# A change to a kernel

A Trainium2 kernel in raw Bass. Each change is traced through the code before it is run; then its result is given, and at the end why.

## The inputs

From the reference program:

~~~python
D_MODEL = 1024
BATCH = 1
SEQ = 2048
DEPTH = 2
DEC_BATCH = 8
DEC_SEQ = 1
PAST_LEN = 2048
PAGE_SIZE = 128
N_A = DEPTH // 2
N_B = DEPTH - N_A
N_HEADS = 16
HEAD_DIM = 64
N_KV = 2
GROUP = N_HEADS // N_KV
D_MAIN = N_HEADS * HEAD_DIM
D_RNN = D_MAIN
N_BLOCKS = 16
BLOCK_W = D_RNN // N_BLOCKS
CONV_W = 4
LRU_C = 8.0
WINDOW = 128
ROPE_THETA = 10000.0
N_MEM = 256
MEM_HEADS = 4
MEM_HD = 128
D_MEMW = MEM_HEADS * MEM_HD
D_IN = 2 * D_MAIN + 2 * D_MEMW
D_CAT = D_MAIN + D_MEMW
EPS = 1e-6
NEG = -1e30
kernel_name = "hawk_yoco_swa_sink_memxattn_step"
_drawn_inputs = setup_inputs
def setup_inputs(seed: int = 0) -> dict:
    key = jax.random.key(seed)
    ks = jax.random.split(key, 25)
    nrm = jax.random.normal
    a0 = jax.random.uniform(ks[20], (N_A, D_RNN), minval=0.9, maxval=0.999)
    return {
        'x_prompt': nrm(ks[0], (BATCH, SEQ, D_MODEL), jnp.float32),
        'x_sample': nrm(ks[1], (DEC_BATCH, DEC_SEQ, D_MODEL), jnp.float32),
        'cache_mem_k': nrm(ks[2], (DEPTH, DEC_BATCH, N_MEM, MEM_HEADS, MEM_HD), jnp.float32),
        'cache_mem_v': nrm(ks[3], (DEPTH, DEC_BATCH, N_MEM, MEM_HEADS, MEM_HD), jnp.float32),
        'state_lru_h': 0.5 * nrm(ks[4], (N_A, DEC_BATCH, D_RNN), jnp.float32),
        'state_conv': nrm(ks[5], (N_A, DEC_BATCH, CONV_W - 1, D_RNN), jnp.float32),
        'cache_win_k': nrm(ks[6], (DEC_BATCH, WINDOW, N_KV, HEAD_DIM), jnp.float32),
        'cache_win_v': nrm(ks[7], (DEC_BATCH, WINDOW, N_KV, HEAD_DIM), jnp.float32),
        'mem_prompt': nrm(ks[8], (BATCH, N_MEM, D_MODEL), jnp.float32),
        'norm_g': 1.0 + 0.05 * nrm(ks[9], (DEPTH, D_MODEL), jnp.float32),
        'w_in': nrm(ks[10], (DEPTH, D_MODEL, D_IN), jnp.float32) * D_MODEL ** -0.5,
        'w_out': nrm(ks[11], (DEPTH, D_CAT, D_MODEL), jnp.float32) * D_CAT ** -0.5,
        'mem_norm_g': 1.0 + 0.05 * nrm(ks[12], (DEPTH, D_MODEL), jnp.float32),
        'w_mem_kv': nrm(ks[13], (DEPTH, D_MODEL, 2 * D_MEMW), jnp.float32) * D_MODEL ** -0.5,
        'conv_w': nrm(ks[14], (N_A, CONV_W, D_RNN), jnp.float32) * CONV_W ** -0.5,
        'conv_b': 0.02 * nrm(ks[15], (N_A, D_RNN), jnp.float32),
        'lru_wa': nrm(ks[16], (N_A, N_BLOCKS, BLOCK_W, BLOCK_W), jnp.float32) * BLOCK_W ** -0.5,
        'lru_ba': 0.1 * nrm(ks[17], (N_A, D_RNN), jnp.float32),
        'lru_wx': nrm(ks[18], (N_A, N_BLOCKS, BLOCK_W, BLOCK_W), jnp.float32) * BLOCK_W ** -0.5,
        'lru_bx': 0.1 * nrm(ks[19], (N_A, D_RNN), jnp.float32),
        'lru_lambda': jnp.log(a0) - jnp.log1p(-a0),
        'kv_norm_g': 1.0 + 0.05 * nrm(ks[21], (D_MODEL,), jnp.float32),
        'w_kv': nrm(ks[22], (D_MODEL, 2 * N_KV * HEAD_DIM), jnp.float32) * D_MODEL ** -0.5,
        'sinks': 0.5 * nrm(ks[23], (N_B, N_HEADS), jnp.float32),
        'final_g': 1.0 + 0.05 * nrm(ks[24], (D_MODEL,), jnp.float32),
    }
def setup_inputs(seed=0):
    import zlib
    import numpy as np
    out = dict(_drawn_inputs(seed))
    spreads = {}
    factors = {}
    for name, (base, spread) in spreads.items():
        noise = np.random.default_rng([zlib.crc32(name.encode()), seed]).standard_normal(out[name].shape)
        drawn = base * np.exp(spread * noise) if base else spread * noise
        out[name] = __import__('jax').numpy.asarray(drawn.astype(out[name].dtype))
    for name, factor in factors.items():
        out[name] = (out[name] * factor).astype(out[name].dtype)
    return out
~~~

## The kernel

This version passes the check below. Parts that the changes do not touch are left out, as marked.

~~~python
import numpy as np
import concourse.bass as bass
from concourse import mybir
from contextlib import ExitStack
F32 = mybir.dt.float32
F32R = mybir.dt.float32r
ALU = mybir.AluOpType
ACT = mybir.ActivationFunctionType
AX_X = mybir.AxisListType.X
D = 1024
KT = D // 128
T = 2048
TT = T // 128
NS = 8
TA = T + NS
CH = 512
NCH = T // CH
DIN = 3072
DMEM = 512
CAT = 1536
NI = CAT // 128
NMH = 4
M = 256
HD = 64
# ... lines 25 to 28 left out
MEM_SCALE = 128 ** -0.5
SWA_SCALE = HD ** -0.5
R_CW, R_CB, R_BA, R_BX, R_LAM, R_G, R_KVG, R_MG, R_ST, R_H0, NR = 0, 4, 5, 6, 7, 8, 10, 11, 13, 37, 45
# ... lines 32 to 36 left out
    def link(self, ins):
        ins.then_inc(self.sem, 1)
        self.n += 1
        self.eng.wait_ge(self.sem, self.base + self.n)
# ... lines 41 to 56 left out
        self.prm = fixed("prm", [128, KT, NR])
        self.dvp = fixed("dvp", [128, KT, 4])
# ... lines 59 to 69 left out
        self.out_t = fixed("out_t", [128, KT, 20])
        self.lru_par = fixed("lru_par", [128, 4])
# ... lines 72 to 107 left out
def start(nc, m, sem, A, outs):
    ld, ids, pr_tr, prm, soft, exp_r = (sem("su_" + s) for s in ("ld", "ids", "tr", "prm", "soft", "exp"))
    mm_ld, mm_ss, mm_x, mm_tr, mm_raw, mm_hh, mm_hl = (sem("mm_" + s) for s in ("ld", "ss", "x", "tr", "raw", "hh", "hl"))
    mk_ld, mk_kt = ([sem(f"mk_{n}{p}") for p in range(2)] for n in ("ld", "kt"))
    mk_hi, mk_lo, mk_done, mk_ev, mk_nt, mk_na, mk_nst, mk_st = (sem("mk_" + s) for s in ("hi", "lo", "done", "ev", "nt", "na", "nst", "st"))
# ... lines 113 to 125 left out
    kmt, vm = m.at("kmt0", [128, NMH, M], V0 + 40992), m.at("vm0", [128, 2, DMEM], V0 + 45088)
# ... lines 127 to 129 left out
    st = m.stat
# ... lines 131 to 347 left out
    def tensor(pe):
# ... lines 349 to 398 left out
        pe.wait_ge(prm, 1)
# ... lines 400 to 408 left out
    return dict(exponential=exponential, sync=sync, sync_end=sync_end, pool=pool, scalar=scalar, vector=vector, softplus=softplus, tensor=tensor,
                x_ss=x_ss, x_rt=x_rt, x_y=x_y, x_tr=x_tr, mk_hi=mk_hi, mk_lo=mk_lo, mk_nt=mk_nt, mk_na=mk_na, soft=soft, prm=prm, ld=ld, x_lo=x_lo, mk_done=mk_done, mk_ev=mk_ev, mk_st=mk_st, mk_nst=mk_nst, mk_kt=mk_kt,
                kmt=kmt, vm=vm, n_ld=len(srcs) + 1 + NS)
def items(nc, m, sem, l, A, st, prior=None):
    P = f"it{l}_"
    names = ("w_hi w_lo b_done g_done b_free g_free kv_ld s_done m_ready e_done p_ready t_done pta_ready "
             "ptv_ready o_done z_ready gz_free n_done n_free zeros").split()
    names += ("ach uc_ready ri_done q2_ready sq_ready a_ready" if l == 0 else
              "cs_ld q_ready d_ready es_done x_cur kc_ld k_ready v_tr v_ready wk_t wk_r wk_out").split()
    B = {n: 0 for n in names}
    if l == 0:
        S = {n: sem(P + n) for n in names}
        loaded, row_stored = ([sem(f"{P}{n}{p}") for p in range(2)] for n in ("w_loaded", "row_stored"))
        stored = [sem(f"{P}stored{p}") for p in range(4)]
    else:
        S = {n: prior["S"][n] if n in prior["S"] else st[n] if n in st else sem(P + n) for n in names}
        loaded, row_stored, stored = prior["loaded"], prior["row_stored"], prior["stored"]
# ... lines 426 to 432 stand in the diff
    after = lambda n, count: (S[n], B[n] + count)
    bd_ld = [sem(P + f"bd_ld{p}") for p in range(2)] if l == 0 else None
    PB, PG, S0, S1, S2, S3, T0, T1 = m.bank
    s_prev, s_cur = (m.psum[:, 2:6, :].rearrange("p b (t a k) -> p (b t) a k", a=2, k=128)[:, :, a, :] for a in range(2))
    V0 = m.V0
    buf = lambda name, shape, off, dt=F32: m.at(P + name, shape, V0 + off, dt)
# ... lines 439 to 448 stand in the diff
    else:
        kT, kV = buf("kT", [128, (TT + 1) * 128], 12288), buf("kV", [128, TT + 1, 128], 12288 + (TT + 1) * 512)
        qT, vh = buf("qT", [128, CH], 29696), [buf(f"vh{i}", [128, 2, 128], 31744 + 1024 * i) for i in range(2)]
        Pm, PTm = buf("Pm", [128, 4, M], 33792), buf("PTm", [128, 2, CH], 37888)
        kmt, vm = buf("kmt", [128, NMH, M], 41984), buf("vm", [128, 2, DMEM], 46080)
        kraw, krot, kcs, vT, wk = buf("kraw", [128, CH], 33792), buf("krot", [128, CH], 35840), buf("kcs", [128, 2, CH], 37888), gh, buf("wk", [128, 128], 35840)
        qraw, cs, qf = buf("qraw", [128, CH], 29696), buf("cs", [128, 2, CH], 44032), [buf(f"qf{i}", [128, CH], 48128 + 2048 * i) for i in range(2)]
        X, PTs = buf("X", [128, 8, W], 39936), buf("PTs", [128, 2, 2, CH], 31744)
# ... lines 457 to 460 left out
    row_bank = {"kv": S3, "mem": S3, "main": S3 if l == 0 else T1}
    NP = (NI - NMH) // 2
    NW = NI + l
    first = {"kv": 0, "mem": l, "main": l + NMH}
    G = NMH * NCH
    def item(kind, i, p):
        return 2 * i + p + first[kind]
    def proj(kind, i, p, c):
        return NCH * item(kind, i, p) + c
    def chunk(kind, i, p, c):
        return NCH * (item(kind, i, p) - l) + c
    def before(i, p, c, n=1):
# ... lines 473 to 475 left out
        return None if i == 0 else (i - 1, (q + 8) // 4, (q + 8) % 4)
    def load_w(s, w):
        s.dma_start(m.w_raw[w % 2][:, :, :], A["w_items"][l][w]).then_inc(loaded[w % 2], 16)
# ... lines 479 to 485 stand in the diff
    def weights_act(act, w, ks=range(KT)):
        act.wait_ge(loaded[w % 2], loaded_0 + 16 * (w // 2 + 1))
        for k in ks:
            nc.scalar.activation(m.w_hi[w % 2][:, k, :], m.w_raw[w % 2][:, k, :], ACT.Copy,
                                 scale=m.prm[:, k, gain(w):gain(w) + 1]).then_inc(S["w_hi"], 1)
    def weights_low(v, w, ks=range(KT)):
        for k in ks:
            v.wait_ge(S["w_hi"], B["w_hi"] + KT * w + k + 1)
            nc.vector.scalar_tensor_tensor(m.w_lo[w % 2][:, k, :], m.w_raw[w % 2][:, k, :], m.prm[:, k, gain(w):gain(w) + 1],
                                           m.w_hi[w % 2][:, k, :].bitcast(F32), ALU.mult, ALU.subtract).then_inc(S["w_lo"], 1)
    def project(pe, kind, i, p, b, c, ready=None):
        ps, w = (PB, PG)[b], item(kind, i, p)
        pe.wait_ge(*after("b_free" if b == 0 else "g_free", proj(kind, i, p, c) + 1))
        for k in range(KT):
            if ready and b == 0:
                ready(pe, c, k)
            if b == 0 and c == 0:
                pe.wait_ge(S["w_lo"], B["w_lo"] + KT * w + k + 1)
            a, al = (x[w % 2][:, k, 128 * b:128 * b + 128] for x in (m.w_hi, m.w_lo))
            x, xl = m.hi[c][:, k, :], m.lo[c][:, k, :]
            for q, (s_, r_) in enumerate(((a, x), (a, xl), (al, x))):
                last = nc.tensor.matmul(ps, s_, r_, start=(k == 0 and q == 0), stop=(k == KT - 1 and q == 2))
        last.then_inc(S["b_done" if b == 0 else "g_done"], 1)
    def project_samples(pe, kind, i, p):
        ps, w = row_bank[kind], item(kind, i, p)
        if w == 0:
            pe.wait_ge(*st["xs_ready"])
        pe.wait_ge(S["n_free"], B["n_free"] + w + 1)
        for k in range(KT):
            for t in (m.w_hi, m.w_lo):
                last = nc.tensor.matmul(ps[0:2 * NS, 0:256], m.xs[:, k, :], t[w % 2][:, k, :],
                                        start=(k == 0 and t is m.w_hi), stop=(k == KT - 1 and t is m.w_lo))
        last.then_inc(S["n_done"], 1)
    def evac_samples(act, kind, i, p):
        w = item(kind, i, p)
        if w >= 2:
            act.wait_ge(row_stored[w % 2], row_stored_0 + 16 * (w // 2))
        act.wait_ge(S["n_done"], B["n_done"] + w + 1)
        nc.scalar.activation(row[w % 2][:, :], row_bank[kind][0:2 * NS, 0:256], ACT.Copy).then_inc(S["n_free"], 1)
    def store_samples(s, kind, i, p):
        w = item(kind, i, p)
        s.wait_ge(S["n_free"], B["n_free"] + w + 2)
        s.dma_start(m.srow_d[:, 256 * w:256 * w + 256], row[w % 2][:, :]).then_inc(row_stored[w % 2], 16)
    def evac_gate(act, kind, i, p, c):
        act.wait_ge(S["g_done"], B["g_done"] + proj(kind, i, p, c) + 1)
        act.wait_ge(S["gz_free"], B["gz_free"] + chunk(kind, i, p, c) + 1)
        nc.scalar.activation(gh[:, :], PG, ACT.Copy, scale=0.5)
        nc.scalar.activation(gth[:, :], PG, ACT.Tanh, scale=0.5).then_inc(S["g_free"], 1)
    def evac_branch(act, kind, i, p, c, dst, scale=1.0):
        act.wait_ge(S["b_done"], B["b_done"] + proj(kind, i, p, c) + 1)
        nc.scalar.activation(dst, PB, ACT.Copy, scale=scale).then_inc(S["b_free"], 1)
    def gate_product(v, kind, i, p, c):
        g = chunk(kind, i, p, c)
        v.wait_ge(S["g_free"], B["g_free"] + proj(kind, i, p, c) + 2)
        if g >= NG:
            v.wait_ge(stored[g % NG], stored_0[g % NG] + 16 * (g // NG))
        nc.vector.scalar_tensor_tensor(gz[g % NG][:, :], gth[:, :], 1.0, gh[:, :], ALU.add, ALU.mult).then_inc(S["gz_free"], 1)
# ... lines 543 to 546 left out
    def store_z(s, kind, i, p, c):
        g = chunk(kind, i, p, c)
        s.wait_ge(S["z_ready"], B["z_ready"] + g + 1)
        s.dma_start(m.z_d[item(kind, i, p) - l, :, c * CH:(c + 1) * CH], gz[g % NG][:, :]).then_inc(stored[g % NG], 16)
    def z_stored(s, g):
        s.wait_ge(stored[g % NG], stored_0[g % NG] + 16 * (g // NG + 1))
    def mem_flip(pe, i, p, c):
        pe.wait_ge(S["p_ready"], B["p_ready"] + chunk("mem", i, p, c) + 1)
# ... lines 555 to 574 left out
    def mem_exp(act, i, p, c):
        act.wait_ge(S["m_ready"], B["m_ready"] + chunk("mem", i, p, c) + 1)
        for t in range(4):
            nc.scalar.activation(Pm[:, t, :], (S0, S1)[t // 2][:, (t % 2) * M:(t % 2 + 1) * M], ACT.Exp,
                                 bias=negm[:, t:t + 1], scale=MEM_SCALE, accum_out=rs[:, t:t + 1]).then_inc(S["e_done"], 1)
    def mem_flip_act(act, i, p, c):
        act.wait_ge(S["t_done"], B["t_done"] + chunk("mem", i, p, c) + 1)
        nc.scalar.activation(PTm[:, 0, :], T0, ACT.Copy).then_inc(S["pta_ready"], 1)
# ... lines 583 to 591 left out
    def mem_norm(v, chn, i, p, c):
        v.wait_ge(S["e_done"], B["e_done"] + 4 * (chunk("mem", i, p, c) + 1))
# ... lines 594 to 596 left out
        r.then_inc(S["p_ready"], 1)
# ... lines 598 to 637 left out
    def mem_dve(v, chn):
        for q, (i, p, c) in enumerate(MEM):
            if c == 0:
                if q == 0:
                    v.wait_ge(*((st["mk_ev"], 8) if l == 0 else after("kv_ld", 32)))
                nc.vector.tensor_copy(vh[p][:, :, :], vm[:, :, (2 * i + p) * 128:(2 * i + p + 1) * 128])
            if q:
                mem_head(v, chn, q - 1)
            if c in (2, 3):
                weights_low(v, item("mem", i, p) + 1, halves[c - 2])
    def mem_sp(s):
        for q, (i, p, c) in enumerate(MEM):
            if c == 0:
                w = item("mem", i, p)
                if w >= 1:
                    s.wait_ge(S["n_done"], B["n_done"] + w)
                    load_w(s, w + 1)
            if q >= 2:
                store_z(s, "mem", *MEM[q - 2])
# ... lines 657 to 755 stand in the diff
                        s.wait_ge(S["ri_done"], B["ri_done"] + q)
                    load_bd(s, i + p, 1 - p)
# ... lines 758 to 769 stand in the diff
            pe.wait_ge(S["v_ready"], B["v_ready"] + c)
        for t in range(4):
            last = nc.tensor.transpose(T0[:, t * 128:(t + 1) * 128], vT[:, t * 128:(t + 1) * 128], m.ident[:, :])
        last.then_inc(S["v_tr"], 1)
    def kv_pe(pe, ready, free):
        for c in range(NCH):
            project(pe, "kv", 0, 0, 0, c, ready)
            free(pe, c)
            project(pe, "kv", 0, 0, 1, c)
            if c:
                kv_flip(pe, c - 1)
        project_samples(pe, "kv", 0, 0)
    def kv_end_pe(pe):
        kv_flip(pe, NCH - 1)
        pe.wait_ge(S["k_ready"], B["k_ready"] + NCH)
        nc.tensor.transpose(T1[:, 0:128], kT[:, TT * 128:(TT + 1) * 128], m.ident[:, :]).then_inc(S["wk_t"], 1)
    def kv_act(act, behind):
        for c in range(NCH):
# ... lines 788 to 793 left out
            nc.scalar.activation(vT[:, :], PG, ACT.Copy).then_inc(S["g_free"], 1)
# ... lines 795 to 800 left out
    def kv_values(act, c):
        act.wait_ge(S["v_tr"], B["v_tr"] + c + 1)
        nc.scalar.activation(kV[:, 4 * c + 1:4 * c + 5, :], T0.rearrange("p (t e) -> p t e", t=4), ACT.Copy).then_inc(S["v_ready"], 1)
    def kv_end_act(act):
        kv_values(act, NCH - 1)
        act.wait_ge(S["wk_t"], B["wk_t"] + 1)
        nc.scalar.activation(wk[:, :], T1[:, 0:128], ACT.Copy).then_inc(S["wk_r"], 1)
    def kv_dve(v, chn):
        for c in range(NCH):
            v.wait_ge(S["b_free"], B["b_free"] + c + 2)
# ... lines 811 to 814 left out
            nc.vector.tensor_tensor(kT[:, 128 + c * CH:128 + (c + 1) * CH], kraw[:, :], krot[:, :], ALU.add).then_inc(S["k_ready"], 1)
            if c in (2, 3):
                weights_low(v, 1, halves[c - 2])
    def kv_sp(s, outs):
        for c in range(NCH):
            if c:
                s.wait_ge(S["k_ready"], B["k_ready"] + c)
            s.dma_start(kcs[:, :, :], A["rope"][:, :, c * CH:(c + 1) * CH]).then_inc(S["kc_ld"], 16)
# ... lines 823 to 825 left out
        s.dma_start(outs["wv_p"][0].rearrange("w g d -> w (g d)"), kV[:, TT, :]).then_inc(S["wk_out"], 16)
    NQ = NCH * 2 * NP
    ipc = lambda q: (q // 8, q // 4 % 2, q % 4)
    def swa_flip(pe, q):
        pe.wait_ge(S["p_ready"], B["p_ready"] + G + q + 1)
        if q:
            pe.wait_ge(S["z_ready"], B["z_ready"] + G + q)
        if q % 4 == 2:
            pe.wait_ge(S["n_free"], B["n_free"] + NMH + 1 + q // 4 + 2)
# ... lines 835 to 838 left out
    def swa_scores(pe, q):
        c = q % NCH
        pe.wait_ge(S["q_ready"], B["q_ready"] + q + 1)
        if q:
            pe.wait_ge(S["m_ready"], B["m_ready"] + G + q)
        else:
            pe.wait_ge(S["z_ready"], B["z_ready"] + G)
            pe.wait_ge(S["n_free"], B["n_free"] + NMH + 2)
            pe.wait_ge(S["zeros"], B["zeros"] + 2)
# ... lines 848 to 941 left out
    def swa_max(v, chn, q):
# ... lines 943 to 949 left out
        if c == 0:
            halves = X[:, :, :].rearrange("p (h t) k -> p h t k", h=2)
# ... lines 952 to 960 left out
        v.wait_ge(S["m_ready"], B["m_ready"] + G + q + 1)
        nc.vector.tensor_tensor(es.rearrange("p (h t) -> p h t", h=2), negm.rearrange("p (h t) -> p h t", h=2),
                                bc(sk[p], 4), ALU.add).then_inc(S["d_ready"], 1)
    def swa_norm(v, chn, q):
        v.wait_ge(S["e_done"], B["e_done"] + NCH * NMH * 4 + q + 1)
# ... lines 966 to 968 left out
        nc.vector.tensor_tensor(X[:, :, :], X[:, :, :], bc(rinv, 128), ALU.mult).then_inc(S["p_ready"], 1)
    def swa_result(v, q):
        v.wait_ge(S["o_done"], B["o_done"] + G + q + 1)
# ... lines 972 to 993 left out
    def swa_sp(s, ahead):
        def table(q):
            if q:
                s.wait_ge(S["q_ready"], B["q_ready"] + q)
            else:
                s.wait_ge(S["s_done"], B["s_done"] + G)
                s.wait_ge(S["m_ready"], B["m_ready"] + G)
            s.dma_start(cs[:, :, :], A["rope"][:, :, q % 4 * CH:(q % 4 + 1) * CH]).then_inc(S["cs_ld"], 16)
        for q in range(NQ + 2):
# ... lines 1003 to 1013 left out
            if q >= 2:
                store_z(s, "main", *ipc(q - 2))
            if q < NQ and q % 4 == 3:
                store_samples(s, "main", *ipc(q)[:2])
    def free_banks(act):
        for n in ("b_free", "g_free", "n_free"):
# ... lines 1020 to 1025 left out
    def rows_all_stored(s):
        for p in range(2):
            s.wait_ge(row_stored[p], row_stored_0 + 16 * ((NW + 1 - p) // 2))
    return dict(S=S, after=after, z_all_stored=z_all_stored, rows_all_stored=rows_all_stored, G=G, NG=NG, NQ=NQ, NW=NW, PB=PB, PG=PG, loaded=loaded, stored=stored, row_stored=row_stored, load_w=load_w, z_stored=z_stored,
                weights_low=weights_low, weights_act=weights_act, free_banks=free_banks, free_gate=free_gate,
                mem_pe=mem_pe, mem_act=mem_act, mem_dve=mem_dve, mem_sp=mem_sp,
# ... lines 1032 to 1038 stand in the diff
    signals = {n: sem(P + n) for n in names} if l == 0 else prior["signals"]
    rows_ld, rows_tr, rows_ev, k_ld, v_ld, qd_zero, qd_r, sc_d, mx_r, ex_d, pr_r, pt_d, pt_e, pv_d, zs_r = (signals[n] for n in names)
    one, all_, n1, nz = 16 * l, 16 * NS * l, l, 3 * l
    N = NMH * NS
    V, H = m.V0 + 50176, m.V0 + (16384 if l == 0 else 32768)
# ... lines 1044 to 1047 left out
    kb = [m.at(P + f"k{b}", [128, NMH, M], places[b]) for b in range(NS)]
# ... lines 1049 to 1051 left out
    pr = m.at(P + "pr", [N, M], V + 1024)
    gz = m.at(P + "gz", [128, NI, NS], V + 2048)
    st = m.at(P + "st", [128, 16], V + 2432)
# ... lines 1055 to 1057 left out
    if l == 0:
# ... lines 1059 to 1061 left out
        uc, t1, thr, thi, ea, et, m1, a2, q2, h = (a(s, k) for k, s in enumerate(("uc", "t1", "thr", "thi", "ea", "et", "m1", "a2", "q2", "h")))
        bd = m.at(P + "bd", [128, KT, 2, 64], m.V0 + 46080)
# ... lines 1064 to 1079 left out
    def sp(s, step):
        if step == 0:
            it["rows_all_stored"](s)
            s.wait_ge(*it["after"]("z_ready", NI * NCH))
# ... lines 1084 to 1087 left out
            if l == 0:
                for q, w in enumerate(("lru_wa", "lru_wx")):
                    for r in range(2):
                        s.dma_start(bd[64 * r:64 * r + 64, :, q, :], A[w][0].rearrange("(k r) c d -> r c k d", r=2)[r]).then_inc(gate_ld, 16)
                s.dma_start(outs["conv_s"][0, :, 0:2, :], A["state_conv"][0, :, 1:3, :]).then_inc(st_out, 16)
            else:
                s.dma_start(kw[:, :, 0:W - 1], A["cache_win_k"][:, :, 1:W]).then_inc(win_ld, 16)
                s.dma_start(vw[0:W - 1, :, :], A["cache_win_v"][:, 1:W].rearrange("b w g d -> w b (g d)")).then_inc(win_ld, 16)
                s.dma_start(cs[:, :], A["rope"][:, :, T], allow_slow_non_contiguous=True).then_inc(win_cs, 16)
# ... lines 1097 to 1307 left out
def output(nc, m, sem, l, A, outs, it, sm, prior=None):
    P = f"op{l}_"
    V0 = m.V0
    after, NW = it["after"], it["NW"]
    names = "whi wlo zhi zlo mmd xn ss yn".split()
    if l == 0:
        w_ld, z_ld, x_ld, sx = ([sem(f"{P}{n}{i}") for i in range(k)] for n, k in (("w_ld", 3), ("z_ld", 2), ("x_ld", 3), ("sx", 3)))
        signals = {n: sem(P + n) for n in names}
    else:
        w_ld, z_ld, x_ld, sx, signals = (prior[n] for n in ("w_ld", "z_ld", "x_ld", "sx", "signals"))
    whi, wlo, zhi, zlo, mmd, xn, ss, yn = (signals[n] for n in names)
    nw, nt, na = NI * l, TT * l, (TT + 1) * l
# ... lines 1320 to 1332 left out
    st = m.stat
# ... lines 1334 to 1346 left out
    def load_w(s, g):
        s.wait_ge(*after("g_done", NCH * (NW - 1) + g + 1))
        s.dma_start(m.wo_raw[:, 4 * g:4 * g + 4, :], A["w_out"][l, 4 * g:4 * g + 4].rearrange("k p n -> p k n")).then_inc(w_ld[g], 16)
    def weights_act(act, g):
        act.wait_ge(w_ld[g], w_0 + 16)
        for k in range(4 * g, 4 * g + 4):
            nc.scalar.activation(m.wo_hi[:, k, :], m.wo_raw[:, k, :], ACT.Copy).then_inc(whi, 1)
    def weights_pool(g):
        for k in range(NI):
            g.wait_ge(whi, nw + k + 1)
            g.tensor_tensor(m.wo_lo[:, k, :], m.wo_raw[:, k, :], m.wo_hi[:, k, :].bitcast(F32), ALU.subtract).then_inc(wlo, 1)
    def load_z(s, t):
        if t % 4 == 0:
            it["z_stored"](s, NCH * (NI - 1) + t // 4)
        if t < 2:
            s.wait_ge(*after("n_done", NW - 1 + t))
        else:
            s.wait_ge(mmd, 2 * na + 2 * (t - 1))
        s.dma_start(m.z_raw[slot(t)][:, :, :], m.z_d[:, :, t * 128:(t + 1) * 128].rearrange("k p t -> p k t")).then_inc(z_ld[t % 2], 16)
    def load_x(s, t):
        if l == 1 and t < 2:
            s.wait_ge(*after("g_done", NCH * NW))
        if nth(t):
            before = tiles_at(place(t))[nth(t) - 1]
            s.wait_ge(yn, na + before + 1)
            if l == 0:
                s.wait_ge(sx[place(t)], t_0 + 16 * nth(t))
        s.dma_start(x_of(t)[0:rows(t), :], xsrc(t)).then_inc(x_ld[place(t)], 16)
    def split_act(act, t):
        act.wait_ge(z_ld[t % 2], t_0 + 16 * (t // 2 + 1))
        if t >= 2:
            act.wait_ge(mmd, 2 * na + 2 * (t - 1))
        nc.scalar.activation(m.z_hi[slot(t)][:, :, :], m.z_raw[slot(t)][:, :, :], ACT.Copy).then_inc(zhi, 1)
    def split_dve(v, t):
        v.wait_ge(zhi, nt + t + 1)
        nc.vector.tensor_tensor(m.z_lo[slot(t)][:, :, :], m.z_raw[slot(t)][:, :, :], m.z_hi[slot(t)][:, :, :].bitcast(F32), ALU.subtract).then_inc(zlo, 1)
# ... lines 1383 to 1405 stand in the diff
            s.dma_start(fg[:, :], A["final_g"].unsqueeze(0).broadcast_to([128, D])).then_inc(fgl, 16)
        for t in range(TT + 1):
            step(sm["sp"], s, t)
            if l == 0:
                s.wait_ge(xn, 2 * na + 2 * (t + 1))
                s.dma_start(xdst(t), x_of(t)[0:rows(t), :]).then_inc(sx[place(t)], 16)
# ... lines 1412 to 1415 left out
            if l == 1:
                s.wait_ge(yn, na + t + 1)
                s.dma_start(xdst(t), y_of(t)[0:rows(t), :]).then_inc(sx[t % 2], 16)
            finish(s, t)
    def stored(s):
        for i in range(3 if l == 0 else 2):
            s.wait_ge(sx[i], t_0 + 16 * len(tiles_at(i)))
    def flipped(act, u):
        act.wait_ge(tr, u + 1)
        if u == 0:
            act.wait_ge(*after("z_ready", NI * NCH))
# ... lines 1427 to 1438 left out
    def chunk_act(act, c):
        act.wait_ge(*((used, c + 1) if c < 2 else (mmd, 2 * TT + 2)))
        if c == 3:
            act.wait_ge(sp_lop, 4)
        for j in range(4):
            nc.scalar.activation(m.hi[c][:, 2 * j:2 * j + 2, :], m.hn[c][:, 2 * j:2 * j + 2, :], ACT.Copy).then_inc(sp_hi, 1)
    def chunk_low(g, tensor_tensor, c, done):
        for j in range(4):
            g.wait_ge(sp_hi, 4 * c + j + 1)
            e = slice(2 * j, 2 * j + 2)
            tensor_tensor(m.lo[c][:, e, :], m.hn[c][:, e, :], m.hi[c][:, e, :].bitcast(F32), ALU.subtract).then_inc(done, 1)
# ... lines 1450 to 1452 left out
    def scalar(act, last):
        for t in range(TT + 1):
# ... lines 1455 to 1464 left out
            act.wait_ge(xn, 2 * na + 2 * (t + 1))
# ... lines 1466 to 1468 left out
            elif t >= 2:
                act.wait_ge(sx[p], t_0 + 16 * (t // 2))
            nc.scalar.activation(y_of(t)[0:n, :], x_of(t)[0:n, :], ACT.Square, accum_out=st[0:n, p:p + 1]).then_inc(ss, 1)
            act.wait_ge(ss, 2 * na + 2 * t + 1)
            nc.scalar.activation(st[0:n, 2 + p:3 + p], st[0:n, p:p + 1], ACT.Sqrt, bias=m.eps[0:n, :], scale=1.0 / D).then_inc(ss, 1)
            step(sm["act"], act, t)
    def vector(v, c, last):
        for t in range(TT + 1):
# ... lines 1477 to 1484 left out
            for h in range(2):
                v.wait_ge(mmd, 2 * na + 2 * t + h + 1)
                x = x_of(t)[0:n, h * 512:(h + 1) * 512]
                nc.vector.tensor_tensor(x, x, bank(t, h)[0:n, :], ALU.add).then_inc(xn, 1)
            v.wait_ge(ss, 2 * na + 2 * t + 2)
            v.wait_ge(xn, 2 * na + 2 * t + 2)
            c.link(nc.vector.reciprocal(st[0:n, 4 + p:5 + p], st[0:n, 2 + p:3 + p]))
            if l == 0:
                nc.vector.tensor_scalar(y_of(t)[0:n, :], x_of(t)[0:n, :], st[0:n, 4 + p:5 + p], None, ALU.mult).then_inc(yn, 1)
            else:
                if t == 0:
                    v.wait_ge(fgl, 16)
                nc.vector.scalar_tensor_tensor(y_of(t)[0:n, :], x_of(t)[0:n, :], st[0:n, 4 + p:5 + p], fg[0:n, :], ALU.mult, ALU.mult).then_inc(yn, 1)
# ... lines 1498 to 1506 left out
    def flip(pe, u):
        pe.wait_ge(yn, na + u + 1)
        if u >= 1:
            pe.wait_ge(hev, u)
        else:
            pe.wait_ge(*after("n_free", NW + 1))
# ... lines 1513 to 1517 left out
    def product(t, h, k, first, end):
        n = rows(t)
        a, b = (z[slot(t)][:, k, :] for z in (m.z_hi, m.z_lo)) if t < TT else (z[:, k, :] for z in (sm["zs_hi"], sm["zs_lo"]))
        wh, wl = (w[:, k, h * 512:(h + 1) * 512] for w in (m.wo_hi, m.wo_lo))
# ... lines 1522 to 1548 stand in the diff
            if FIRST <= t <= LAST:
                sm["pe"](pe, t - FIRST)
        if l == 1:
            return
        pe.wait_ge(sm["zs_r"], sm["zs_0"] + 3)
        for k in range(NI):
            for h in range(2):
                last = product(TT, h, k, k == 0, k == NI - 1)
                if k == NI - 1:
                    last.then_inc(mmd, 1)
            if k % 4 == 3 and k < NI - 1:
                last.then_inc(used, 1)
# ... lines 1561 to 1567 stand in the diff
    return made
def build(nc, A, outs):
    with ExitStack() as ctx:
        m = Mem(nc, ctx)
        sem = lambda name: nc.alloc_semaphore(name=name)
        A["mem_v"] = outs["mem_v"]
        st = start(nc, m, sem, A, outs)
        st.update(soft_n=23, xs_ready=(st["x_lo"], TT + 1))
        it0 = items(nc, m, sem, 0, A, st)
        sm0 = samples(nc, m, sem, 0, A, outs, it0)
        op0 = output(nc, m, sem, 0, A, outs, it0, sm0)
        again = dict(k_ready="x_y", v_tr="x_tr", v_ready="x_rt", x_cur="x_ss", wk_t="mk_nt", wk_r="mk_na", es_done="mk_hi", d_ready="mk_lo")
        ended = dict(x_y=TT + 1, x_tr=TT + 1, x_rt=TT + 1, x_ss=TT + 1, mk_nt=4, mk_na=4, mk_hi=8, mk_lo=8)
        it1 = items(nc, m, sem, 1, A, dict({n: st[o] for n, o in again.items()}, ended={n: ended[o] for n, o in again.items()},
                                           xs_ready=(op0["xs_lo"], 1)), it0)
# ... lines 1583 to 1585 left out
        def between_layers_sp(s, t):
            if t == 8:
                for p in range(2):
                    s.wait_ge(st["mk_kt"][p], 16)
                s.wait_ge(st["mk_st"], 16 * 4)
                s.dma_start(it1["kmt"][:, :, :].rearrange("p h m -> p (h m)"), m.kmt_d).then_inc(it1["S"]["kv_ld"], 16)
                s.dma_start(it1["vm"][:, :, :], A["mem_v"][1, 0].rearrange("(t p) h d -> p t (h d)", p=128)).then_inc(it1["S"]["kv_ld"], 16)
            if t in (TT - 2, TT - 1):
                s.wait_ge(op0["mmd"], 2 * (t + 1))
                s.wait_ge(op0["yn"], t + 1)
                s.wait_ge(op0["sx"][t % 2], 16 * (TT // 2))
                it1["load_w"](s, t - (TT - 2))
        with nc.Block() as block:
            @block.sync
            def _(s):
                st["sync"](s)
                s.wait_ge(st["mk_done"], 7)
                it0["load_w"](s, 0)
                st["sync_end"](s)
                s.wait_ge(st["mk_done"], 8)
                it0["load_w"](s, 1)
                it0["mem_sp"](s)
                it0["lru_sp"](s, op0["ahead_sp"])
                op0["sync"](s, between_layers_sp)
                op0["stored"](s)
                s.wait_ge(op0["yn"], TT + 1)
# ... lines 1612 to 1614 left out
                op1["sync"](s, lambda s, t: None)
                op1["stored"](s)
                s.wait_ge(st["mk_nst"], 16 * 4)
# ... lines 1618 to 1632 stand in the diff
                op0["chunk_low"](g, g.tensor_tensor, 3, op0["sp_lop"])
                kT, kV = it1["zeroed"]
                g.wait_ge(op0["sp_lo"], 8)
                g.memset(kT[:, 0:128], 0.0).then_inc(it1["S"]["zeros"], 1)
                g.memset(kV[:, 0, :], 0.0).then_inc(it1["S"]["zeros"], 1)
# ... lines 1638 to 1640 left out
            def _(act):
                it0["free_banks"](act)
                st["scalar"](act)
                it0["weights_act"](act, 0)
                st["exponential"](act)
                it0["mem_act"](act)
                it0["lru_act"](act, op0["ahead_act"])
                def last(act):
                    it1["weights_act"](act, 0)
# ... lines 1650 to 1673 left out
            def _(pe):
# ... lines 1675 to 1679 left out
                it0["mem_pe"](pe, chunk_ready)
                it0["lru_pe"](pe)
                op0["tensor"](pe, 0)
                def next_ready(pe, c, k):
                    if c == 0 and k == 0:
                        pe.wait_ge(op0["xn"], 2 * (TT - 1))
                    op0["chunk_ready"](pe, c, k)
                it1["kv_pe"](pe, next_ready, lambda pe, c: op0["flip"](pe, TT) if c == 0 else None)
# ... lines 1688 to 1695 stand in the diff
_INS = ["x_prompt", "x_sample", "cache_mem_k", "cache_mem_v", "state_lru_h", "state_conv", "cache_win_k", "cache_win_v",
        "mem_prompt", "norm_g", "w_out", "mem_norm_g", "w_mem_kv", "conv_w", "conv_b", "lru_wa", "lru_ba",
        "lru_wx", "lru_bx", "lru_lambda", "kv_norm_g", "sinks", "final_g"]
_OUTS = [("y_p", (1, T, D)), ("y_s", (NS, 1, D)), ("mem_k", (2, 1, M, NMH, 128)), ("mem_v", (2, 1, M, NMH, 128)),
         ("lru_p", (1, 1, D)), ("conv_p", (1, 1, 3, D)), ("wk_p", (1, W, 2, HD)), ("wv_p", (1, W, 2, HD)),
         ("lru_s", (1, NS, D)), ("conv_s", (1, NS, 3, D)), ("wk_s", (128, NS, W)), ("wv_s", (NS, W, 2, HD))]
def rope_table():
    half = HD // 2
    inv = (np.float32(10000.0) ** (-np.arange(half, dtype=np.float32) / np.float32(half))).astype(np.float32)
    pos = np.concatenate([np.arange(T), np.full(NS, T)]).astype(np.float32)
# ... lines 1706 to 1708 left out
    for r in range(8):
        d = 16 * (r // 2 % 2)
        q[16 * r:16 * r + 16, 0] = cos[:TA, d:d + 16].T
        q[16 * r:16 * r + 16, 1] = sin[:TA, d:d + 16].T * (-1.0 if r % 2 == 0 else 1.0)
# ... lines 1713 to 1722 left out
def kernel(**inputs):
# ... lines 1724 to 1739 left out
    for name, a in laid.items():
        arrays[f"in_{name}"] = a
        A[name] = nc.dram_tensor(f"in_{name}", a.shape, mybir.dt.from_np(a.dtype), kind="ExternalInput").ap()
# ... lines 1743 to 1751 left out
~~~

## The check

Each version is built for the chip and then run in the instruction-level simulator with its race detector on. The run must end, and the outputs must be finite and agree with the reference within bounds. A version can fail by a data race, a semaphore race, a deadlock, NaN or inf, wrong values, a read of memory that it has not written, or a refusal by the build. The simulator fills memory that was never written with NaN and refuses most reads of bytes that still belong to an earlier tile.

## Change 1, to the kernel above

~~~diff
--- before.py
+++ after.py
@@ -426,7 +426,7 @@
         B.update({n: NCH * NI for n in ("b_done", "g_done", "b_free", "g_free", "z_ready", "gz_free")},
                  **{n: NI for n in ("n_done", "n_free")}, w_hi=KT * NI, w_lo=KT * NI,
                  **{n: NCH * NMH for n in ("s_done", "m_ready", "p_ready", "t_done", "pta_ready", "ptv_ready", "o_done")},
-                 e_done=4 * NCH * NMH, zeros=9, **st["ended"])
+                 e_done=4 * NCH * NMH, zeros=1, **st["ended"])
     loaded_0 = row_stored_0 = 16 * (NI // 2) * l
     stored_0 = [8 * NCH * NI * l] * 2 + [0] * 2
     NG = 2 if l == 0 else 4
@@ -439,10 +439,10 @@
     gth, gh = buf("gth", [128, CH], 0), buf("gh", [128, CH], 2048)
     gz = [buf(f"gz{i}", [128, CH], 4096 + 2048 * i) for i in range(NG)]
     if l == 0:
-        u_sb, uc = buf("u_sb", [128, 3 + T], 8192), buf("uc", [128, CH], 16416)
+        u_sb, uc = buf("u_sb", [128, 3 + T], 8192), [buf(f"uc{i}", [128, CH], o) for i, o in enumerate((16416, 49184))]
         thr, thi, tt_, m1, a2, q2 = (buf(n, [128, CH], 18464 + 2048 * k) for k, n in enumerate(("thr", "thi", "tt", "m1", "a2", "q2")))
         aa, hh = ([buf(f"{n}{i}", [128, CH], o + 2048 * i) for i in range(2)] for n, o in (("aa", 30752), ("hh", 34848)))
-        bd = [[buf(f"bd{p}{g}", [128, 128], 38944 + 1024 * p + 512 * g) for g in range(2)] for p in range(2)]
+        bd = [[buf(f"bd{p}{g}", [128, 64], 38944 + 512 * p + 256 * g) for g in range(2)] for p in range(2)]
         kmt, vm = st["kmt"], st["vm"]
         qT, PTm, Pm = buf("qT", [128, CH], 24608), buf("PTm", [128, 2, CH], 26656), buf("Pm", [128, 4, M], 34848)
         vh = [buf(f"vh{i}", [128, 2, 128], 32800 + 1024 * i) for i in range(2)]
@@ -479,7 +479,7 @@
     def load_bd(s, i, p):
         for g, w in enumerate(("lru_wa", "lru_wx")):
             for r in range(2):
-                s.dma_start(bd[p][g][64 * r:64 * r + 64, 64 * r:64 * r + 64],
+                s.dma_start(bd[p][g][64 * r:64 * r + 64, :],
                             A[w][0].rearrange("n c d -> (n c) d")[128 * (2 * i + p) + 64 * r:128 * (2 * i + p) + 64 * r + 64, :]).then_inc(bd_ld[p], 16)
     gain = lambda w: R_KVG if l == 1 and w == 0 else R_G + l
     halves = (range(0, KT // 2), range(KT // 2, KT))
@@ -657,99 +657,127 @@
             if c == NCH - 1:
                 store_samples(s, "mem", i, p)
     LRU = [(j // 8, j // 4 % 2, j % 4) for j in range(2 * NP * NCH)]
+    NL = len(LRU)
+    def lru_gates(pe, q):
+        i, p, c = LRU[q]
+        if c == 0:
+            pe.wait_ge(bd_ld[p], 64 * (i + 1))
+        pe.wait_ge(S["uc_ready"], B["uc_ready"] + q + 1)
+        if q:
+            pe.wait_ge(S["a_ready"], B["a_ready"] + q)
+        for g in range(2):
+            for r in range(2):
+                e, o = slice(64 * r, 64 * r + 64), slice(64 * (r ^ g), 64 * (r ^ g) + 64)
+                last = nc.tensor.matmul((S0, S1)[g][o, :], bd[p][g][e, :], uc[q % 2][e, :], start=True, stop=True)
+        last.then_inc(S["ri_done"], 1)
     def lru_pe(pe):
-        for q, (i, p, c) in enumerate(LRU):
-            project(pe, "main", i, p, 0, c)
+        for q in range(NL + 1):
+            if q < NL:
+                project(pe, "main", *LRU[q][:2], 0, q % 4)
             if q == 0:
                 mem_flip(pe, *MEM[-1])
-            project(pe, "main", i, p, 1, c)
+            else:
+                lru_gates(pe, q - 1)
+            if q < NL:
+                project(pe, "main", *LRU[q][:2], 1, q % 4)
             if q == 0:
                 mem_values(pe, *MEM[-1])
-            if c == 0:
-                pe.wait_ge(bd_ld[p], 64 * (i + 1))
-            pe.wait_ge(S["uc_ready"], B["uc_ready"] + q + 1)
-            nc.tensor.matmul(S0, bd[p][0][:, :], uc[:, :], start=True, stop=True)
-            nc.tensor.matmul(S1, bd[p][1][:, :], uc[:, :], start=True, stop=True).then_inc(S["ri_done"], 1)
-            if c == NCH - 1:
-                project_samples(pe, "main", i, p)
+            if q < NL and q % 4 == 3:
+                project_samples(pe, "main", *LRU[q][:2])
+    def lru_tanh(act, chn, q):
+        i, p, c = LRU[q]
+        par = m.lru_par
+        if c == 0:
+            chn.link(nc.scalar.activation(par[:, :], m.dvp[:, 2 * i + p, :], ACT.Copy))
+        act.wait_ge(S["ri_done"], B["ri_done"] + q + 1)
+        chn.link(nc.scalar.activation(thr[:, :], S0, ACT.Tanh, bias=par[:, 2:3], scale=0.5))
+        for r in range(2):
+            e, o = slice(64 * r, 64 * r + 64), slice(64 - 64 * r, 128 - 64 * r)
+            nc.scalar.activation(thi[e, :], S1[o, :], ACT.Tanh, bias=par[e, 3:4], scale=0.5)
+        nc.scalar.activation(aa[c % 2][:, :], thr[:, :], ACT.Exp, bias=par[:, 0:1], scale=par[:, 0:1])
+        nc.scalar.activation(tt_[:, :], thr[:, :], ACT.Tanh, bias=par[:, 1:2], scale=par[:, 1:2]).then_inc(S["a_ready"], 1)
     def lru_sqrt(act, q):
         act.wait_ge(S["q2_ready"], B["q2_ready"] + q + 1)
         nc.scalar.activation(q2[:, :], q2[:, :], ACT.Sqrt, scale=0.25).then_inc(S["sq_ready"], 1)
     def lru_act(act, ahead):
-        par = m.lru_par
         chn = Chain(act, S["ach"])
-        for q, (i, p, c) in enumerate(LRU):
+        for q in range(NL + 2):
             if q == 0:
                 mem_exp(act, *MEM[-1])
                 act.wait_ge(st["soft"], st["soft_n"])
-            if q and c == 0:
-                act.wait_ge(S["a_ready"], B["a_ready"] + q)
-            evac_branch(act, "main", i, p, c, u_sb[:, 3 + c * CH:3 + (c + 1) * CH])
-            if c == 0:
-                chn.link(nc.scalar.activation(par[:, :], m.dvp[:, 2 * i + p, :], ACT.Copy))
-            if q:
-                lru_sqrt(act, q - 1)
-            evac_gate(act, "main", i, p, c)
+            if q >= 2:
+                lru_sqrt(act, q - 2)
+            if q % 4 in (1, 2) and q < NL - 4:
+                weights_act(act, item("main", *LRU[q][:2]) + 1, halves[q % 4 - 1])
+            if q < NL:
+                c = q % 4
+                evac_branch(act, "main", *LRU[q], u_sb[:, 3 + c * CH:3 + (c + 1) * CH])
+            if 1 <= q <= NL:
+                lru_tanh(act, chn, q - 1)
+            ahead(act, q)
+            if q < NL:
+                evac_gate(act, "main", *LRU[q])
             if q == 0:
                 mem_flip_act(act, *MEM[-1])
-            if c in (1, 2) and item("main", i, p) + 1 < NW:
-                weights_act(act, item("main", i, p) + 1, halves[c - 1])
-            act.wait_ge(S["ri_done"], B["ri_done"] + q + 1)
-            nc.scalar.activation(thi[:, :], S1, ACT.Tanh, bias=par[:, 3:4], scale=0.5)
-            chn.link(nc.scalar.activation(thr[:, :], S0, ACT.Tanh, bias=par[:, 2:3], scale=0.5))
-            nc.scalar.activation(aa[c % 2][:, :], thr[:, :], ACT.Exp, bias=par[:, 0:1], scale=par[:, 0:1])
-            nc.scalar.activation(tt_[:, :], thr[:, :], ACT.Tanh, bias=par[:, 1:2], scale=par[:, 1:2]).then_inc(S["a_ready"], 1)
-            if c == NCH - 1:
-                evac_samples(act, "main", i, p)
-            ahead(act, q)
-        lru_sqrt(act, len(LRU) - 1)
+            if q < NL and q % 4 == 3:
+                evac_samples(act, "main", *LRU[q][:2])
+    def lru_conv(v, chn, q):
+        i, p, c = LRU[q]
+        f, x = 2 * i + p, uc[q % 2][:, :]
+        pr = lambda j: m.prm[:, f, j:j + 1]
+        u = lambda k: u_sb[:, c * CH + k:c * CH + k + CH]
+        v.wait_ge(S["b_free"], B["b_free"] + proj("main", i, p, c) + 2)
+        chn.link(nc.vector.tensor_scalar(x, u(0), pr(R_CW), pr(R_CB), ALU.mult, ALU.add))
+        chn.link(nc.vector.scalar_tensor_tensor(x, u(1), pr(R_CW + 1), x, ALU.mult, ALU.add))
+        chn.link(nc.vector.scalar_tensor_tensor(x, u(2), pr(R_CW + 2), x, ALU.mult, ALU.add))
+        nc.vector.scalar_tensor_tensor(x, u(3), pr(R_CW + 3), x, ALU.mult, ALU.add).then_inc(S["uc_ready"], 1)
+        if c == NCH - 1:
+            nc.vector.tensor_copy(m.out_t[:, f, 1:4], u_sb[:, T:T + 3])
+    def lru_root(v, chn, q):
+        c = q % 4
+        v.wait_ge(S["a_ready"], B["a_ready"] + q + 1)
+        nc.vector.scalar_tensor_tensor(m1[:, :], thi[:, :], 1.0, uc[q % 2][:, :], ALU.add, ALU.mult)
+        chn.link(nc.vector.tensor_tensor(a2[:, :], aa[c % 2][:, :], aa[c % 2][:, :], ALU.mult))
+        nc.vector.scalar_tensor_tensor(q2[:, :], a2[:, :], 1.0, tt_[:, :], ALU.add, ALU.mult).then_inc(S["q2_ready"], 1)
     def lru_scan(v, chn, q):
         i, p, c = LRU[q]
         v.wait_ge(S["sq_ready"], B["sq_ready"] + q + 1)
         chn.link(nc.vector.tensor_tensor(m1[:, :], m1[:, :], q2[:, :], ALU.mult))
         init = 0.0 if c == 0 else hh[(c + 1) % 2][:, CH - 1:CH]
         chn.link(nc.vector.tensor_tensor_scan(hh[c % 2][:, :], aa[c % 2][:, :], m1[:, :], init, ALU.mult, ALU.add))
-        gate_product(v, "main", i, p, c)
         gate_result(v, "main", i, p, c, hh[c % 2][:, :])
         if c == NCH - 1:
             nc.vector.tensor_copy(m.out_t[:, 2 * i + p, 0:1], hh[c % 2][:, CH - 1:CH])
     def lru_dve(v, chn, ahead):
-        for q, (i, p, c) in enumerate(LRU):
-            f = 2 * i + p
-            pr = lambda j: m.prm[:, f, j:j + 1]
+        for q in range(NL + 2):
             if q == 0:
                 mem_head(v, chn, G - 1)
-                v.wait_ge(S["zeros"], B["zeros"] + 9)
-            v.wait_ge(S["b_free"], B["b_free"] + proj("main", i, p, c) + 2)
-            u = lambda k: u_sb[:, c * CH + k:c * CH + k + CH]
-            chn.link(nc.vector.tensor_scalar(uc[:, :], u(0), pr(R_CW), pr(R_CB), ALU.mult, ALU.add))
-            chn.link(nc.vector.scalar_tensor_tensor(uc[:, :], u(1), pr(R_CW + 1), uc[:, :], ALU.mult, ALU.add))
-            chn.link(nc.vector.scalar_tensor_tensor(uc[:, :], u(2), pr(R_CW + 2), uc[:, :], ALU.mult, ALU.add))
-            nc.vector.scalar_tensor_tensor(uc[:, :], u(3), pr(R_CW + 3), uc[:, :], ALU.mult, ALU.add).then_inc(S["uc_ready"], 1)
-            if c == NCH - 1:
-                nc.vector.tensor_copy(m.out_t[:, f, 1:4], u_sb[:, T:T + 3])
+                v.wait_ge(S["zeros"], B["zeros"] + 1)
+                v.wait_ge(st["mk_st"], 16 * 4)
+                v.wait_ge(st["mk_nst"], 16 * 4)
+            if 1 <= q <= NL:
+                gate_product(v, "main", *LRU[q - 1])
+            if q >= 2:
+                lru_scan(v, chn, q - 2)
+            if q < NL:
+                lru_conv(v, chn, q)
             if q == 0:
                 mem_result(v, *MEM[-1])
-            else:
-                lru_scan(v, chn, q - 1)
-            if c in (2, 3) and item("main", i, p) + 1 < NW:
-                weights_low(v, item("main", i, p) + 1, halves[c - 2])
-            v.wait_ge(S["a_ready"], B["a_ready"] + q + 1)
-            v.wait_ge(S["uc_ready"], B["uc_ready"] + q + 1)
-            nc.vector.scalar_tensor_tensor(m1[:, :], thi[:, :], 1.0, uc[:, :], ALU.add, ALU.mult)
-            chn.link(nc.vector.tensor_tensor(a2[:, :], aa[c % 2][:, :], aa[c % 2][:, :], ALU.mult))
-            nc.vector.scalar_tensor_tensor(q2[:, :], a2[:, :], 1.0, tt_[:, :], ALU.add, ALU.mult).then_inc(S["q2_ready"], 1)
+            if q % 4 in (2, 3) and q < NL - 4:
+                weights_low(v, item("main", *LRU[q][:2]) + 1, halves[q % 4 - 2])
+            if 1 <= q <= NL:
+                lru_root(v, chn, q - 1)
             ahead(v, q)
-        lru_scan(v, chn, len(LRU) - 1)
     def lru_sp(s, ahead):
-        for q, (i, p, c) in enumerate(LRU):
-            if c == 0:
+        for q in range(NL + 2):
+            if q < NL and q % 4 == 0:
+                i, p, c = LRU[q]
                 w = item("main", i, p)
                 if w + 1 < NW:
                     s.wait_ge(S["n_done"], B["n_done"] + w)
                     load_w(s, w + 1)
                 if q == 0:
-                    s.wait_ge(S["zeros"], B["zeros"] + 8)
+                    s.wait_ge(S["p_ready"], B["p_ready"] + G)
                     load_bd(s, 0, 0)
                 if (i, p) != (NP - 1, 1):
                     if q >= 4:
@@ -758,12 +786,11 @@
             if q == 0:
                 store_z(s, "mem", *MEM[-2])
                 store_z(s, "mem", *MEM[-1])
-            else:
-                store_z(s, "main", *LRU[q - 1])
-            if c == NCH - 1:
-                store_samples(s, "main", i, p)
+            if q >= 2:
+                store_z(s, "main", *LRU[q - 2])
+            if q < NL and q % 4 == 3:
+                store_samples(s, "main", *LRU[q][:2])
             ahead(s, q)
-        store_z(s, "main", *LRU[-1])
     def kv_flip(pe, c):
         pe.wait_ge(S["g_free"], B["g_free"] + c + 2)
         if c:
@@ -1032,7 +1059,7 @@
                 lru_pe=lru_pe, lru_act=lru_act, lru_dve=lru_dve, lru_sp=lru_sp,
                 swa_pe=swa_pe, swa_act=swa_act, swa_dve=swa_dve, swa_sp=swa_sp,
                 kv_pe=kv_pe, kv_end_pe=kv_end_pe, kv_act=kv_act, kv_end_act=kv_end_act, kv_dve=kv_dve, kv_sp=kv_sp,
-                kmt=kmt, vm=vm, zeroed=(bd, u_sb) if l == 0 else (kT, kV))
+                kmt=kmt, vm=vm, zeroed=u_sb if l == 0 else (kT, kV))
 def samples(nc, m, sem, l, A, outs, it, prior=None):
     P = f"sm{l}_"
     names = "rows_ld rows_tr rows_ev k_ld v_ld qd_zero qd_r sc_d mx_r ex_d pr_r pt_d pt_e pv_d zs_r".split()
@@ -1383,23 +1410,23 @@
     def ahead_sp(s, q):
         if 29 <= q <= 31:
             load_w(s, q - 29)
-        if q == 30 + l:
+        if q == 31:
             load_z(s, 0)
             load_x(s, 0)
-        if q == 31 + l:
+        if q == 32:
             load_z(s, 1)
             load_x(s, 1)
     def ahead_act(act, q):
-        if q == 30 + l:
+        if q == 31:
             split_act(act, 0)
         if 29 + l <= q <= 31:
             weights_act(act, q - 29 - l)
-        if q == 31 + l:
+        if q == 32:
             split_act(act, 1)
     def ahead_dve(v, q):
-        if q == 30 + l:
+        if q == 31:
             split_dve(v, 0)
-        if q == 31 + l:
+        if q == 32:
             split_dve(v, 1)
     def sync(s, finish):
         if l == 1:
@@ -1522,27 +1549,38 @@
         for q, (s_, r_) in enumerate(((a, wh), (a, wl), (b, wh))):
             last = nc.tensor.matmul(bank(t, h)[0:n, :], s_, r_, start=(first and q == 0), stop=(end and q == 2))
         return last
+    def first(pe, h, ks):
+        if 0 in ks:
+            if h == 0:
+                pe.wait_ge(zlo, nt + 1)
+            pe.wait_ge(*after(("b_free", "g_free")[h], NCH * NW + 1))
+        for k in ks:
+            if h == 0:
+                pe.wait_ge(wlo, nw + k + 1)
+            last = product(0, h, k, k == 0, k == NI - 1)
+        if NI - 1 in ks:
+            last.then_inc(mmd, 1)
     def half(pe, t, h):
         if h == 0:
             if t < TT:
                 pe.wait_ge(zlo, nt + t + 1)
             else:
                 pe.wait_ge(sm["zs_r"], sm["zs_0"] + 3)
-        if t == 0:
-            pe.wait_ge(*after(("b_free", "g_free")[h], NCH * NW + 1))
-        elif t == 1 and h == 0:
+        if t == 1 and h == 0:
             pe.wait_ge(*(after("a_ready", 32) if l == 0 else after("m_ready", it["G"] + it["NQ"])))
         elif t >= 2 and h == 0:
             pe.wait_ge(xn, 2 * na + 2 * (t - 1))
         for k in range(NI):
-            if t == 0 and h == 0:
-                pe.wait_ge(wlo, nw + k + 1)
             last = product(t, h, k, k == 0, k == NI - 1)
         last.then_inc(mmd, 1)
     def tensor(pe, done):
+        if done == 0:
+            for ks in (range(0, 8), range(8, NI)):
+                for h in range(2):
+                    first(pe, h, ks)
         for t in range(TT + (l == 1)):
             for h in range(2):
-                if 2 * t + h >= done:
+                if 2 * t + h >= max(done, 2):
                     half(pe, t, h)
                 if l == 0 and h == 0 and t >= 1:
                     flip(pe, t - 1)
@@ -1561,7 +1599,7 @@
             if k == 5:
                 flip(pe, TT - 1)
     made = dict(w_ld=w_ld, z_ld=z_ld, x_ld=x_ld, signals=signals, ahead_sp=ahead_sp, ahead_act=ahead_act, weights_act=weights_act, ahead_dve=ahead_dve, weights_pool=weights_pool, sync=sync, stored=stored,
-                scalar=scalar, vector=vector, tensor=tensor, half=half, mmd=mmd, xn=xn, yn=yn, sx=sx)
+                scalar=scalar, vector=vector, tensor=tensor, half=half, first=first, mmd=mmd, xn=xn, yn=yn, sx=sx)
     if l == 0:
         made.update(flip=flip, flipped=flipped, chunk_act=chunk_act, chunk_low=chunk_low, chunk_ready=chunk_ready, samples_low=samples_low,
                     sp_lo=sp_lo, sp_lop=sp_lop, xs_lo=xs_lo)
@@ -1618,15 +1656,9 @@
                 s.wait_ge(*it1["after"]("wk_out", 32))
             @block.gpsimd
             def _(g):
-                bd, u_sb = it0["zeroed"]
-                for p in range(2):
-                    for q in range(2):
-                        for r in range(2):
-                            g.memset(bd[p][q][64 * r:64 * r + 64, 64 * (1 - r):64 * (1 - r) + 64], 0.0).then_inc(it0["S"]["zeros"], 1)
-                g.wait_ge(it0["S"]["zeros"], 8)
                 st["pool"](g)
                 g.wait_ge(st["x_lo"], TT + 1)
-                g.memset(u_sb[:, 0:3], 0.0).then_inc(it0["S"]["zeros"], 1)
+                g.memset(it0["zeroed"][:, 0:3], 0.0).then_inc(it0["S"]["zeros"], 1)
                 op0["weights_pool"](g)
                 sm0["pool"](g)
                 op0["chunk_low"](g, g.tensor_tensor, 2, op0["sp_lop"])
@@ -1688,8 +1720,11 @@
                 it1["mem_pe"](pe, None, it1["kv_end_pe"])
                 def tail(pe, j, h):
                     if j == 0:
-                        op1["half"](pe, 0, h)
-                    elif h == 1:
+                        op1["first"](pe, h, range(0, 8))
+                    elif h == 0:
+                        for half in range(2):
+                            op1["first"](pe, half, range(8, NI))
+                    else:
                         op1["half"](pe, 1, 0)
                 it1["swa_pe"](pe, tail)
                 op1["tensor"](pe, 3)
~~~

### Trace

**Step 1. Inventory.**
- Layer-1 base of `zeros` goes 9→1.
- `uc` becomes two buffers, at V0+16416 and V0+49184. `bd` shrinks to [128,64] per gate, and `load_bd` writes it without the diagonal placement.
- LRU phase, PE: `lru_gates` issues four 64×64 matmuls into S0/S1, one iteration late.
- LRU phase, ACT: `lru_tanh` runs one iteration late and `lru_sqrt` two. `ahead` now precedes `evac_gate` and `evac_samples`. The `a_ready` wait before `evac_branch` goes.
- LRU phase, DVE: product q-1, scan q-2, conv q, root q-1; new waits on `mk_st` and `mk_nst`.
- LRU phase, SP: 34 trips, `store_z` at q-2, and `load_bd` behind `p_ready` instead of `zeros` 8.
- `zeroed` returns only `u_sb`, and the Pool memsets of `bd` go.
- `ahead_sp`, `ahead_act`, `ahead_dve`: tile 0 at q=31 and tile 1 at q=32 for both layers.
- `first` splits tile 0 of the output product into k 0..7 and 8..11, for both layers; `tensor` and `tail` use it.

**Step 2. zeros.** Pool now increments once in layer 0 (`memset(it0["zeroed"][:, 0:3]...)`). DVE waits `B["zeros"] + 1` with B=0. Layer 1 starts at 1 and waits for +2 after two memsets. The counts agree.

**Step 3. Gate matmuls.** Does every block meet its own weights? For g=0, rows 64r go to S0 partitions 64r. For g=1, r=0 goes to S1[64:128] and r=1 to S1[0:64]. `lru_tanh` reads S1 at `64 - 64 * r` into `thi[e]` with `par[e, 3:4]`, which undoes the swap. All 128×64 elements of `bd` are written by DMA, so the missing zero memset leaves nothing unread. Inside one bank, the two row tiles write disjoint quadrants; the Trainium skill's PSUM page measures the collision per bank × quadrant, although AWS's wording there is stricter. Between trips, `a_ready` ≥ q holds the overwrite until the tanh reads of q-1 are done. For q=0, `uc_ready` 1 follows `mem_head` on DVE, whose `mem_norm` waited for the exponentials reading S0/S1.

**Step 4. uc, u_sb and the intermediates.** `lru_conv(q)` rewrites `uc[q % 2]` after `lru_root(q-2)`, which waited `a_ready`, hence `ri_done`, hence the matmuls. `lru_root(q-1)` has lost its `uc_ready` wait, but `a_ready` q implies PE saw `uc_ready` q. Is `u_sb` overwritten early at q=4? ACT first performs `lru_sqrt(2)`, waiting `q2_ready` 3; that comes from `lru_root(2)`, after `lru_conv(3)` on the strict FIFO DVE. The removed wait is covered. `thi`, `tt_` and `aa` are protected by the same `q2_ready` wait.

**Step 5. Space of uc[1].** Bytes are 49184..51232 past V0. `vm0` ends at 45088+4096=49184, so it abuts. The samples' `bd` (46080..50176) overlaps, but its load follows the z_ready 48 wait, after the last root. Whatever occupies V..V+1024 there, possibly written by `sm0["pool"]`, is in lines left out; nothing is concluded. The users of that area in `start` are also left out; the waits on `mk_st` and `mk_nst` for 64 point to them.

**Step 6. gz rotation.** At DVE q=4, `gate_product(3)` has g=19 and waits stored[1] ≥ 16·9, which covers g=17, main chunk 1, stored by SP at q=3. That needs z_ready 18 from `lru_scan(1)` on DVE at q=3. No cycle. At ACT q=4, `evac_gate` needs that product, which is at the head of DVE q=4.

**Step 7. bd reload.** SP at q=4 waits `ri_done` 4. PE issues `lru_gates(3)` at q=4 after projecting item 5, whose weights were loaded at SP q=0. It needs `a_ready` 3 (ACT q=3) and `uc_ready` 4 (DVE q=3). At q=3 ACT calls `ahead` with nothing inside, so `evac_samples` is reached and SP's `store_samples` for item 4 completes.

**Step 8. The last samples trip, q=31.** Does the moved `ahead` matter once it contains waits? SP runs, in order:
- `store_z(29)`;
- `store_samples(s, "main", 3, 1)`, with w = 2·3+1+4 = 11, which executes `s.wait_ge(S["n_free"], B["n_free"] + w + 2)`, that is n_free ≥ 13;
- `ahead(s, 31)`: `load_w(s, 2)`, `load_z(s, 0)`, `load_x(s, 0)`.

ACT runs, in order: `lru_sqrt(29)`, `evac_branch(31)`, `lru_tanh(30)`, `ahead(act, 31)`, `evac_gate(31)`, `evac_samples` for w=11. Inside `ahead_act` at 31, `split_act(act, 0)` executes `act.wait_ge(z_ld[t % 2], ...16)`, then `weights_act(act, 2)` executes `act.wait_ge(w_ld[g], w_0 + 16)` with g=2.

Who raises `z_ld[0]`? Only `load_z`, first called at q=31 in `ahead_sp`, behind SP's n_free wait. `w_ld[2]` likewise comes only from `load_w(s, 31-29)`.

Who raises n_free to 13? The initial credit is 1, as `project_samples` waits w+1 and its item-0 trip needs one. `evac_samples` of items 0..10 makes 12. The thirteenth is `evac_samples` of item 11, behind `ahead(act, 31)` on ACT. The output phase's `after("n_free", NW + 1)`, also 13, agrees that no spare increment exists.

So SP waits for ACT, and ACT waits for a DMA that SP has not issued. `build` passes `op0["ahead_act"]` and `op0["ahead_sp"]` straight in, so no wrapper changes this.

**Step 9. Does another engine break the cycle?** PE completes `project_samples` for item 11, but n_done is not what SP lacks. DVE's `split_dve(0)` waits `zhi` from the blocked ACT. Pool's `weights_pool` waits `whi` 12, also from ACT. In the old order ACT evacuated the samples before `ahead`, and tile 0's z load was issued at q=30; both escapes are gone.

**Step 10. Remaining places.** At q=29 and 30 no `store_samples` exists, so SP reaches `load_w(0)` and `load_w(1)` and ACT proceeds. The `first` split keeps start at k=0 and stop at k=11 in separate banks for each h, and `mmd` rises once per half. In layer 0, `tensor` skips 2t+h < 2, so tile 0 is not repeated. In layer 1, `tensor(pe, 3)` skips tile 0 and the first half of tile 1, which `tail` handled.

**Step 11. Weighing.** The hidden owner of V..V+1024 is only a possible race. The cycle between `store_samples` on SP and `split_act` on ACT at q=31 occurs on every schedule. The forecast is that the run stops there, near the end of layer 0's LRU phase, and does not finish.

Verdict before the run: it deadlocks (chance of passing: 3 in 100).

### Result

The version deadlocked.

~~~text
DeadlockException: Deadlock detected!
simulate(): machine quiescent with 23 timeline(s) still parked — deadlock:
  core 0 I-1122: parked on SemWait { wait: SyncWait { sync_type: semaphore, id: 208, ant_name: Some("op0_whi"), wait_mode: sem_ge_imm, wait_value: Some(9), wait_reg: None }, receive_overhead_ns: 35 }
  core 0 I-11355: parked on SemWait { wait: SyncWait { sync_type: semaphore, id: 211, ant_name: Some("op0_zlo"), wait_mode: sem_ge_imm, wait_value: Some(1), wait_reg: None }, receive_overhead_ns: 12 }
  core 0 I-2209: parked on SemWait { wait: SyncWait { sync_type: semaphore, id: 200, ant_name: Some("op0_z_ld0"), wait_mode: sem_ge_imm, wait_value: Some(16), wait_reg: None }, receive_overhead_ns: 8 }
[cut]
~~~

## Trying a fix

Step 8 found this. The `op0_z_ld0` wait for 16 is ACT's `split_act(0)`; `op0_zlo` 1 is PE's `first`, and `op0_whi` 9 is Pool's `weights_pool`. The listing is cut before SP's wait. `evac_samples` must precede `ahead` on ACT; moving it leaves SP's order untouched.

~~~diff
--- before.py
+++ after.py
@@ -715,5 +715,4 @@
             if 1 <= q <= NL:
                 lru_tanh(act, chn, q - 1)
-            ahead(act, q)
             if q < NL:
                 evac_gate(act, "main", *LRU[q])
@@ -722,4 +721,5 @@
             if q < NL and q % 4 == 3:
                 evac_samples(act, "main", *LRU[q][:2])
+            ahead(act, q)
     def lru_conv(v, chn, q):
         i, p, c = LRU[q]
~~~

At q=31 ACT now raises `n_free` to 13 before it waits for `z_ld[0]` and `w_ld[2]`, so SP can issue both loads. `evac_gate(31)` needs `gate_product(30)`, which does not depend on `ahead`. At q=32, `load_z(1)` needs only `n_done` 12. No count changes. The remaining risk is the overlap of `uc[1]` with the samples' area from V, whose users stand in left-out lines; the deadlock may have hidden a race there. Chance of passing: 77 in 100.

The patched version passed the check.

The run confirms that the stop is gone, in the simulator only, since the patched version was not run on a chip. The patch cures the cycle, and gives up `ahead` before `evac_gate` on ACT.

"`evac_samples` must precede `ahead` on ACT" is too strong: SP's printed order is the other side to mend. Of the samples' area from V, the placement of `pr` at V+1024 is printed; the instructions that use it are left out.

## Why change 1 failed

The rule comes from the code: each engine meets its waits in program order, so two engines stop when each waits for an increment that the other issues only after its own wait. Before the change SP had the same order, but ACT called `evac_samples` before `ahead`, and that alone kept the trip at `q == 31` from closing the cycle. A chip would hang too, as an unsatisfiable set of waits in the Trainium skill's page on debugging hangs; not run.

The trace in hindsight. The verdict was right, and Step 8 found the real cycle.

Step 9 is false in "Pool's `weights_pool` waits `whi` 12": the loop waits 1, 2, 3 and so on, and stops at 9. It is also false in "both escapes are gone": the load of tile 0 at `q == 30` was no escape, since `weights_act(act, 2)` at `q == 31` would still wait for `w_ld[2]`, which SP loads in that same trip.

Step 5 stops short in "V..V+1024", repeated in Step 11. V is V0+50176 and `uc[1]` ends at V0+51232, so it reaches V+1056, 32 bytes into `pr` at V+1024.

Step 8's initial credit rests on the left-out `free_banks`, as it infers it from printed waits. The possible race of Step 5 rests on left-out lines. The patched version keeps the same placement and raised no race there, which settles the doubt for the simulator alone.

To carry over. When a call that waits for a prefetched load is moved ahead of an evacuation on one engine, check that no engine on the way to that load waits for the evacuation before it does its part. Look above all at the trips where the call holds waits.
